# A change to a kernel

A Trainium2 kernel in raw Bass. Each change is traced through the code before it is run; then its result is given, and at the end why.

## The inputs

From the reference program:

~~~python
D_MODEL = 1024
BATCH = 1
SEQ = 512
DEPTH = 2
N_MIXERS = 2
N_GDN_LAYERS = (DEPTH + N_MIXERS - 1) // N_MIXERS
N_MLA_LAYERS = DEPTH // N_MIXERS
GDN_HEADS = 8
GDN_HEAD_DIM = 128
GDN_KEY_DIM = GDN_HEADS * GDN_HEAD_DIM
GDN_VALUE_DIM = GDN_HEADS * GDN_HEAD_DIM
GDN_CONV = 4
GDN_CHUNK = 64
GDN_IN = 2 * GDN_KEY_DIM + 2 * GDN_VALUE_DIM + 2 * GDN_HEADS
MLA_HEADS = 8
MLA_NOPE = 128
MLA_ROPE = 64
MLA_V = 128
MLA_Q_RANK = 384
MLA_KV_RANK = 256
MLA_IN = MLA_Q_RANK + MLA_KV_RANK + MLA_ROPE
ROPE_THETA = 10000.0
Q_BLOCK = 128
D_FF = ((8 * D_MODEL + 3 * 256 - 1) // (3 * 256)) * 256
N_MOD = 6
EPS = 1e-6
CHUNK = 64
MEM_LEN = 256
NEG_INF = -1e30
A_Q_HEADS = 8
A_KV_HEADS = 2
A_HEAD_DIM = 64
A_WINDOW = 128
A_WIN_CHUNKS = A_WINDOW // CHUNK
A_WIDTH = A_Q_HEADS * A_HEAD_DIM
B_HEADS = 4
B_KEY_DIM = 128
B_VAL_DIM = 128
B_WIDTH = B_HEADS * B_VAL_DIM
ROT_BASE = 10000.0
C_WIDTH = D_MODEL
C_CONV = 3
X_HEADS = 4
X_HEAD_DIM = D_MODEL // X_HEADS
ODD_IN = 4 * C_WIDTH
def setup_inputs(seed=0):
    out = dict(first_inputs(seed))
    for name, value in second_inputs(seed + 1).items():
        if name != "x":
            out[name + "_2"] = value
    return out
def setup_inputs(seed=0):
    import zlib
    import numpy as np
    out = dict(_drawn_inputs(seed))
    spreads = {}
    factors = {'gdn_norm_g': 3.212,
     'mla_q_norm_g': 8.0,
     'mla_kv_norm_g': 6.393,
     'e_norm_2': 5.453,
     'e_sink_2': 64.0,
     'o_norm_2': 17.451,
     'o_conv_b_2': 64.0,
     'c_norm_2': 8.0,
     'c_mem_norm_2': 8.0,
     'final_norm_2': 29.912}
    for name, (base, spread) in spreads.items():
        noise = np.random.default_rng([zlib.crc32(name.encode()), seed]).standard_normal(out[name].shape)
        drawn = base * np.exp(spread * noise) if base else spread * noise
        out[name] = __import__('jax').numpy.asarray(drawn.astype(out[name].dtype))
    for name, factor in factors.items():
        out[name] = (out[name] * factor).astype(out[name].dtype)
    return out
~~~

## The kernel

This version passes the check below. Parts that the changes do not touch are left out, as marked.

~~~python
from contextlib import ExitStack, contextmanager
import numpy as np
import concourse.bass as bass
from concourse import mybir
ALU = mybir.AluOpType
ACT = mybir.ActivationFunctionType
AX_X = mybir.AxisListType.X
F32 = mybir.dt.float32
F32R = mybir.dt.float32r
I32 = mybir.dt.int32
P = 128
T = 512
TT = T // P
# ... lines 14 to 24 left out
HALF = 64
TABLES = ["ident", "ones", "upto", "decay_neg", "strict", "causal_neg", "band_neg0", "band_neg1"]
HALF_TABLES = ["ident64"] + [f"level{n}" for n in range(6)]
def tables():
    i = np.arange(P)
    row, col = i[:, None], i[None, :]
# ... lines 31 to 40 left out
    row, col = i[:, None] % HALF, i[None, 0:HALF]
# ... lines 42 to 87 left out
VEC_ROWS = P + sum(n for _, n in VEC_B)
TWO_PI = 2 * np.pi
ADA_ROWS = 2
ADA_HEAD = 8
ADA_LAYER = 6 * D // (ADA_ROWS * P)
# ... lines 93 to 96 left out
class Own:
    def __init__(self, eng, sem):
        self.eng, self.sem, self.base, self.off, self.n = eng, sem, 0, 0, 0
    def __call__(self, ins):
        ins.then_inc(self.sem, 1)
# ... lines 102 to 108 left out
    def each(self, i, per, count, start=0):
# ... lines 110 to 115 left out
def build(nc, a, out):
    ctx = ExitStack()
    with ctx:
        def sb(name, shape, dt=F32):
            return ctx.enter_context(nc.sbuf_tensor(name, shape, dt))
        def sem(name):
            return ctx.enter_context(nc.semaphore(name))
# ... lines 123 to 137 left out
        tb = sb("tb", [P, 2, T])
        yt = sb("yt", [P, T])
        vraw, osq, ors, head_out = yt[:], A[:, 11], A[:, 10], A[:, 11]
        tab = sb("tab", [P, len(TABLES) * P + len(HALF_TABLES) * HALF])
        def table(name):
            if name in HALF_TABLES:
                at = len(TABLES) * P + HALF_TABLES.index(name) * HALF
                return tab[:, at:at + HALF]
            n = TABLES.index(name)
            return tab[:, n * P:(n + 1) * P]
        ident, ones = table("ident"), table("ones")
        vec = sb("vec", [P, 2 * P])
        at, col = 0, {}
        for group, base in ((VEC_A, 0), (VEC_B, P)):
            at = base
            for name, n in group:
                col[name] = vec[:, at:at + n]
                at += n
            assert at <= base + P
# ... lines 157 to 162 left out
        cw = sb("cw", [P, 24, 4])
        tok = sb("tok", [P, 5, TT, 8])
        tmp8 = sb("tmp8", [P, 4, TT, 8])
        inv = sb("inv", [P, 2, TT * HALF])
        Xs, XTs, Ps = inv[:, 0], inv[:, 1], A[:, 12, 0:TT * HALF]
        S = sb("S", [P, 2, P])
        mx, nm, esum, rinv = sb("mx", [P, 2]), sb("nm", [P, 2]), sb("esum", [P, 2]), sb("rinv", [P, 2])
# ... lines 170 to 179 stand in the diff
        r_q, r_g, r_k, r_v, r_tok = (A[:, 3], WIDE[:, 0]), (A[:, 15], WIDE[:, 1]), A[:, 12], A[:, 13], A[:, 14]
        r_masked = (cbc[:, 0:T], cbc[:, T:2 * T])
        def e_slab(i, j):
            name = f"e_w{i}" if i >= 0 else "e_a0"
            return SLAB0[name] + j, USE0[name] // 2 + j // 2
        def r_slab(i, j):
            return e_slab(i, j + (2 if i < 3 else 0))
# ... lines 187 to 202 left out
        yt_ready, yh_ready, y_ready = sem("yt_ready"), sem("yh_ready"), sem("y_ready")
# ... lines 204 to 214 left out
        g = {n: sem("g_" + n) for n in (
            "abT", "ab", "gates", "gsum", "conv", "silu", "sq", "ss", "rn", "rows", "kb", "qn", "dec", "erow", "gram", "ktr",
            "vtr", "xt", "x", "xq", "p_ps", "p", "xp", "tok", "v", "wt_ps", "wt", "v_ps", "vn", "s_ps", "s", "o_ps", "osq", "oss",
            "ors", "gs", "qd", "edec", "zab", "azb", "sp", "eb", "gexp")}
        m = {n: sem("m_" + n) for n in (
            "c", "sq", "ss", "rs", "chi", "clo", "part", "q", "ang", "sin", "kvt", "vtok", "g", "mem")}
        block = ctx.enter_context(nc.Block())
        def slab_view(t, kc, cols=P):
# ... lines 223 to 228 stand in the diff
            return w.rearrange("(k p) (n c) -> n p k c", p=P, c=cols)
        @block.sync
        def _(sp):
            def load(s, src, kc, cols=P):
                if s >= 2:
                    sp.wait_ge(w_split, s - 1)
                sp.dma_start(slab_view(stage[s % 2], kc, cols), src).then_inc(w_loaded[s % 2], 16)
            def load_ada(n):
                if n >= 2:
                    sp.wait_ge(ada_summed, n - 1)
                rows = a["ada_t"][n // ADA_LAYER].rearrange("(n r p) k -> n p r k", p=P, r=ADA_ROWS)
                sp.dma_start(adaw[n % 2], rows[n % ADA_LAYER]).then_inc(ada_loaded[n % 2], 16)
# ... lines 241 to 261 left out
            sp.dma_start(cbc[:], a["c"].broadcast_to((P, D))).then_inc(c_in, 16)
            for n in range(2):
                load_ada(n)
            sp.dma_start(bc8[:, 0, :], a["gdn_a_log"].broadcast_to((P, 8))).then_inc(par_in, 16)
            sp.dma_start(bc8[:, 1, :], a["gdn_dt_bias"].broadcast_to((P, 8))).then_inc(par_in, 16)
            sp.dma_start(bc8[:, 2, :], a["e_sink_2"].broadcast_to((P, 8))).then_inc(par_in, 16)
# ... lines 268 to 333 left out
            rows = out[0].rearrange("(t p) d -> t p d", p=P)
            for t in range(TT):
                sp.wait_ge(scaled_out[t], 1)
                sp.dma_start(rows[t], otok[:, t]).then_inc(out_done, 16)
            sp.wait_ge(out_done, 16 * TT)
        @block.gpsimd
        def _(pool):
            def split(s, n):
# ... lines 342 to 347 left out
                pool.tensor_tensor(low[:, 0:n], raw[:, 0:n], high[:, 0:n].bitcast(F32), ALU.subtract).then_inc(w_split, 1)
# ... lines 349 to 361 left out
        def _(pe):
# ... lines 363 to 366 left out
            def halves(s, kc=KD, cols=P):
                return slab_view(wH[s % WSLOTS], kc, cols), slab_view(wL[s % WSLOTS], kc, cols)
# ... lines 369 to 376 left out
            def slab(s, slot, uses, xh, xl, kc=KD, n=T):
                pe.wait_ge(w_split, s + 1)
                free(slot, uses)
                product(acc[slot], s, xh, xl, kc, n).then_inc(slab_done, 1)
# ... lines 381 to 407 left out
            def turn_over(bank, tiles, width=P):
                for n, tile in enumerate(tiles):
                    mm = pe.transpose(bank[:, n * width:(n + 1) * width], tile, ident)
                return mm
            def norm_squares():
                for k in range(KD):
                    pe.wait_ge(sq_ready, k + 1)
                    pe.matmul(SS[:], ones, sq[:, k % 2, :], start=k == 0, stop=k == KD - 1).then_inc(ss_done, 1)
            def final_squares():
# ... lines 417 to 419 left out
                pe.matmul(B7[:], ones, tb[:, 0, :], start=False, stop=True).then_inc(fss_done, 1)
            def summed_squares(r):
                pe.wait_ge(sq_summed, SUM0[r] + 6)
                pe.matmul(SS[:], ones, sq[:, 1, :], start=True, stop=False).then_inc(ss_done, 1)
                pe.wait_ge(sq_ready, KD * r + KD)
                pe.matmul(SS[:], ones, sq[:, 0, :], start=False, stop=True).then_inc(ss_done, 1)
            def out_turn(k):
# ... lines 427 to 429 left out
                turn_over((B4, B5)[k % 2], [A[:, k, t * P:(t + 1) * P] for t in range(TT)]).then_inc(turned, 1)
# ... lines 431 to 488 left out
            rows = VEC_ROWS - P
            pe.transpose(B3[:, P:VEC_ROWS], A[0:rows, 17, 0:P], ident[0:rows, 0:rows]).then_inc(turned, 1)
            pe.wait_ge(x_in, 16)
            xtok = A[:, 0:8].rearrange("p (t a) c -> p t (a c)", t=TT)
            for k in range(KD):
                if k >= 2:
                    pe.wait_ge(x_ready, k - 1)
                turn_over((B4, B5)[k % 2], [xtok[:, t, k * P:(k + 1) * P] for t in range(TT)]).then_inc(turned, 1)
            norm_squares()
            pe.wait_ge(w_split, 2)
            for k in range(KD):
# ... lines 500 to 502 left out
                pe.matmul(B3[:], h, hL[:, k, :], start=False, stop=False)
                mm = pe.matmul(B3[:], l, hH[:, k, :], start=False, stop=k == KD - 1)
            mm.then_inc(slab_done, 2)
            def gates_of_tokens():
                pe.wait_ge(g["abT"], 1)
                for t in range(TT):
                    mm = pe.transpose(B3[:, 16 * t:16 * t + 16], A[0:16, 12, t * P:(t + 1) * P], ident[0:16, 0:16])
                mm.then_inc(g["ab"], 1)
            def gate_sums():
                pe.wait_ge(g["gates"], 1)
                gflat = tok[:, 4].rearrange("p t h -> p (t h)")
                pe.matmul(B4[:, 0:32], table("upto"), gflat, start=True, stop=True)
                pe.matmul(B4[:, 32:64], ones, gflat, start=True, stop=True).then_inc(g["gsum"], 1)
            q, k_, v, gs0, E, dec, gs1, LT, kdec, XT, ktok, wT, Pm, vn = (A[:, n] for n in range(14))
# ... lines 517 to 521 left out
            def head_squares(i):
                for j, bank in enumerate((B3, B7)):
                    pe.wait_ge(g["sq"], i * 2 + j + 1)
                    pe.matmul(bank[:], ones, sq[:, j, :], start=True, stop=True).then_inc(g["ss"], 1)
            def head_rows(i):
                if i:
                    pe.wait_ge(g["s"], i * 3)
                for t in range(TT):
                    pe.matmul(SS[:, t * P:(t + 1) * P], tok[:, 4, t, i:i + 1].broadcast_to((P, P)), table("upto"), start=True, stop=True)
                for t in range(TT):
                    mm = pe.matmul(B5[:, t * P:(t + 1) * P], tok[:, 1, t, i:i + 1].broadcast_to((P, P)), ident, start=True, stop=True)
                mm.then_inc(g["rows"], 1)
            def head(i, ahead):
# ... lines 535 to 545 stand in the diff
                pe.wait_ge(g["kb"], i + 1)
                for t in range(TT):
                    c = slice(t * P, (t + 1) * P)
                    mm = pe.matmul(B3[:, c], k_[:, c], Pm[:, c], start=True, stop=True)
                mm.then_inc(g["gram"], 1)
                fill(5, 7)
                pe.wait_ge(g["qn"], i + 1)
                if i:
                    pe.wait_ge(g["ors"], i)
                for t in range(TT):
                    c = slice(t * P, (t + 1) * P)
                    mm = pe.matmul(B4[:, c], k_[:, c], q[:, c], start=True, stop=True)
                mm.then_inc(g["gram"], 1)
# ... lines 559 to 578 stand in the diff
                mm.then_inc(g["p_ps"], 1)
                fill(20, 22)
                pe.wait_ge(g["p"], i * 6 + 6)
                pe.wait_ge(g["xt"], i * 7 + 6)
                for t in range(TT):
                    mm = pe.matmul(half_block(B5, t, 0), half_block(Ps, t, 1), own_block(XT, t, 1), start=True, stop=True)
                mm.then_inc(g["xp"], 1)
# ... lines 586 to 588 left out
                for t in range(TT):
                    c = slice(t * P, (t + 1) * P)
                    mm = pe.matmul(B3[:, c], ktok[:, c], XT[:, c], start=True, stop=True)
# ... lines 592 to 594 left out
                for t in range(TT):
                    c = slice(t * P, (t + 1) * P)
                    mm = pe.matmul(B4[:, c], XT[:, c], v[:, c], start=True, stop=t == 0)
                    if t:
                        pe.wait_ge(g["wt"], i + 1)
                        pe.wait_ge(g["s"], i * 3 + t)
                        mm = pe.matmul(B4[:, c], wT[:, c], S[:, t % 2, :], start=False, stop=True)
                    mm.then_inc(g["v_ps"], 1)
                    if t:
                        pe.matmul(B6[:, c], S[:, t % 2, :], E[:, c], start=True, stop=False)
                    fill(24 + t, 25 + t)
                    pe.wait_ge(g["vn"], i * 4 + t + 1)
                    if t < TT - 1:
                        pe.matmul(B5[:, c], kdec[:, c], vn[:, c], start=True, stop=True).then_inc(g["s_ps"], 1)
                    mm = pe.matmul(B6[:, c], vn[:, c], attn[:, c], start=t == 0, stop=True)
# ... lines 610 to 615 left out
                pe.matmul(B4[:], ones, osq, start=True, stop=True).then_inc(g["oss"], 1)
# ... lines 617 to 638 left out
            def attend(base, units, score, widths, pv, fill=None):
                for u in range(units + 2):
                    if u < units:
                        pe.wait_ge(exp_done, base + u + 1)
                        score(u, (B3, B4)[u % 2]).then_inc(sc_ready, 1)
                    if 1 <= u <= units:
# ... lines 645 to 650 left out
                        turn_over((B5, B6)[w % 2], [Pb[:, t * P:(t + 1) * P] for t in range(widths[w])]).then_inc(tr_ready, 1)
# ... lines 652 to 656 left out
            def latent_q(i, n):
# ... lines 658 to 660 left out
                product(acc[n], SLAB0["mla"] + i * 3, cqH, cqL, 3, cols=256, at=P * n).then_inc(slab_done if n else m["part"], 1)
            def latent_pair(i, ahead):
# ... lines 663 to 665 left out
                product(SS, s0 + 1, cqH, cqL, 3).then_inc(slab_done, 1)
                pe.wait_ge(w_split, s0 + 3)
                for n in range(2):
                    free(n, u0 + 1)
                    product(acc[n], s0 + 2, ckH, ckL, 2, cols=512, at=P * n).then_inc(m["part"], 1)
# ... lines 671 to 715 left out
            turn_over(B7, [A[:, 1, t * P:(t + 1) * P] for t in range(TT)]).then_inc(m["kvt"], 1)
# ... lines 717 to 730 left out
            def window_turn(u):
# ... lines 732 to 736 left out
                turn_over(B5, [Pb[:, hh, b * P:(b + 1) * P] for hh in range(2) for b in range(n)]).then_inc(e_tr, 1)
            def window_values(u):
# ... lines 739 to 741 left out
                if t == 0:
                    pe.wait_ge(m["vtok"], 1)
                    if i:
                        pe.wait_ge(yt_ready, 8 + 2 * i - 1)
                for b in range(n):
                    for hh in range(2):
                        at = (t - n + 1 + b) * P + 64 * (i // 2)
# ... lines 749 to 751 left out
            def ret_turn(j):
# ... lines 753 to 755 left out
                turn_over(SS, [r_v[:, t * P:(t + 1) * P] for t in range(TT)]).then_inc(r_vt, 1)
# ... lines 757 to 764 left out
            def ret_values(j, t):
                if t == 0 and j:
                    pe.wait_ge(yt_ready, 8 + 2 * j)
# ... lines 768 to 770 left out
            def ret_squares(j):
                pe.wait_ge(r_osq, j + 1)
                pe.matmul(SS[:], ones, sq[:, 0, :], start=True, stop=True).then_inc(r_oss, 1)
            def e_window(i):
                cuts = (4, 4, 4) if i < 3 else (3, 3, 2)
                j, at = i - 1, 0
# ... lines 777 to 779 left out
                for t in range(TT):
                    u = i * TT + t
                    window_scores(u)
                    at = fill(cuts[0])
# ... lines 784 to 790 left out
                    at = fill(cuts[1])
# ... lines 792 to 800 left out
                    at = fill(cuts[2])
# ... lines 802 to 901 left out
        def _(act):
# ... lines 903 to 918 left out
            def rstd_of(r, out=rstd[:]):
                inv_sqrt(ss_done, SS0[r + 1], out, SS[:], 1.0 / D).then_inc(rstd_ready, 1)
# ... lines 921 to 950 left out
            def high_y(n, chunk, src=None):
                if src is None:
                    act.wait_ge(yt_ready, n - YT_SKIP[0] + 1)
# ... lines 954 to 956 left out
            def copy_sum(b, s, out, func=ACT.Copy, n=T, wait=slab_done):
# ... lines 958 to 960 left out
                act.activation(out, acc[b][:, 0:n], func).then_inc(taken[b], 1)
# ... lines 962 to 964 left out
            def memory_rows(r):
# ... lines 966 to 973 left out
                for t in range(2):
                    ins = act.activation(mtok[:, t], mtok[:, t], ACT.Copy, scale=mss[:, 2 + t:3 + t])
                ins.then_inc(m["mem"], 1)
# ... lines 977 to 996 left out
            for k in range(KD):
                act.wait_ge(turned, k + 2)
                act.activation(xT[:, k, :], (B4, B5)[k % 2][:], ACT.Copy).then_inc(x_ready, 1)
# ... lines 1000 to 1016 left out
            q, k_, v, gs0, E, dec, gs1, LT, kdec, XT, ktok, wT, Pm, vn = (A[:, n] for n in range(14))
            gs, attn = (gs0, gs1), dec
            pads = A[:, 14:18].rearrange("p a c -> p (a c)")[:, 0:3 * 516].rearrange("p (n c) -> p n c", n=3)
            def head_sum(i, j):
# ... lines 1021 to 1023 left out
                if i:
                    act.wait_ge(*((g["qd"], i), (g["ktr"], i), (g["vtr"], i))[j])
                act.activation(row, acc[b][:], ACT.Copy, scale=cw[:, j * 8 + i, 3:4]).then_inc(taken[b], 1)
# ... lines 1027 to 1033 left out
            def head_rnorms(i):
                for j, (bank, times) in enumerate(((B3, 1.0), (B7, P ** -0.5))):
                    inv_sqrt(g["ss"], i * 2 + j + 1, tb[:, j, :], bank[:], 1.0, times, load=False).then_inc(g["rn"], 1)
            def head_gate(i):
                copy_sum(1, SLAB0["gdn"] + i * 4 + 3, gs[i % 2])
            def head_start(i):
# ... lines 1040 to 1042 left out
                act.activation(E, SS[:], ACT.Exp).then_inc(g["erow"], 1)
            def head_end(i):
                inv_sqrt(g["oss"], i + 1, ors, B4[:], 1.0 / P, load=False).then_inc(g["ors"], 1)
                act.wait_ge(yt_ready, i + 1)
                high_y(i, i, head_out)
            def head(i, ahead):
# ... lines 1049 to 1057 left out
                act.activation(wT, B3[:], ACT.Copy, scale=-1.0).then_inc(g["wt"], 1)
                for t in range(TT):
                    c = slice(t * P, (t + 1) * P)
                    act.wait_ge(g["v_ps"], i * 4 + t + 1)
                    act.activation(vn[:, c], B4[:, c], ACT.Copy).then_inc(g["vn"], 1)
# ... lines 1063 to 1074 left out
                act.activation(osq, B6[:], ACT.Square).then_inc(g["osq"], 1)
# ... lines 1076 to 1097 left out
            act.dma_start(A[:, 11].bitcast(I32), a["positions"].broadcast_to((P, T))).then_inc(wide_in, 16)
            act.dma_start(WIDE[:, 2:8], a["wide"].rearrange("p (a c) -> p a c", c=T)).then_inc(wide_in, 16)
# ... lines 1100 to 1107 left out
            inv_sqrt(m["ss"], 3, tb[:, 0, :], B3[:], 1.0 / 384).then_inc(m["rs"], 1)
            inv_sqrt(m["ss"], 5, tb[:, 1, :], B4[:], 1.0 / 256, load=False).then_inc(m["rs"], 1)
# ... lines 1110 to 1113 left out
            def attend(base, units, scale, widths, pt=None):
                for u in range(units + 1):
# ... lines 1116 to 1121 left out
                    if u >= 1:
# ... lines 1123 to 1125 left out
                        if pt is None:
                            act.wait_ge(pv_done, base + w + 1)
                            act.activation(A[:, PT[w % 2], 0:n], (B5, B6)[w % 2][:, 0:n], ACT.Copy).then_inc(pt_ready, 1)
# ... lines 1129 to 1152 left out
            act.activation(A[:, 2], B7[:], ACT.Copy).then_inc(m["vtok"], 1)
# ... lines 1154 to 1165 left out
            def window_copy(u):
# ... lines 1167 to 1170 left out
                act.activation(A[:, PT[u % 2], 0:n], B5[:, 0:n], ACT.Copy).then_inc(e_pt, 1)
# ... lines 1172 to 1177 left out
            def ret_norm(j):
                act.wait_ge(r_pv, j * 4 + 4)
                act.activation(sq[:, 0, :], B6[:], ACT.Square).then_inc(r_osq, 1)
                inv_sqrt(r_oss, j + 1, tb[:, 1, :], SS[:], 1.0 / P, load=False).then_inc(r_ors, 1)
                high_y(17 + 2 * j, 4 + j)
            def e_window(i):
# ... lines 1184 to 1205 left out
                if i < 4:
                    act.wait_ge(r_vt, i + 1)
                    act.activation(r_tok, SS[:], ACT.Copy).then_inc(r_vtok, 1)
# ... lines 1209 to 1248 left out
            inv_sqrt(ss_done, SS0[9], mss[:, 0:TT], SS[:, 0:TT], 1.0 / D, load=False).then_inc(rstd_ready, 1)
# ... lines 1250 to 1253 left out
        def _(dve):
# ... lines 1255 to 1259 left out
            def tiles(t):
                return t.rearrange("p (t c) -> p t c", c=P)
            def on_tiles(t, width=P):
                return t.unsqueeze(1).broadcast_to((P, TT, width))
            def ada_sum(n, rows=range(ADA_ROWS)):
                if 0 in rows:
                    dve.wait_ge(ada_loaded[n % 2], (n // 2 + 1) * 16)
                for row in rows:
                    at, w = n * ADA_ROWS + row, adaw[n % 2][:, row]
                    ins = dve.tensor_tensor_reduce(out=w, in0=w, in1=cbc[:], scale=1.0, scalar=vec[:, at:at + 1], op0=ALU.mult,
                                                   op1=ALU.add, accum_out=modT[:, at:at + 1])
                if ADA_ROWS - 1 in rows:
                    ins.then_inc(ada_summed, 1)
            def gain_of(n, gain, at):
                dve.wait_ge(ada_summed, (at + 8) // ADA_ROWS)
                own(dve.scalar_tensor_tensor(out=gainA[:, n], in0=modT[:, at:at + 8], scalar=1.0, in1=gain,
                                             op0=ALU.add, op1=ALU.mult))
            def norm(which, gain, shift):
# ... lines 1278 to 1283 left out
                def low(k, j):
                    dve.wait_ge(hh_ready, 8 * n + k + 1)
                    dve.scalar_tensor_tensor(out=hL[:, k, :], in0=tn[j][:], scalar=shift[:, k:k + 1],
                                             in1=hH[:, k, :].bitcast(F32), op0=ALU.add, op1=ALU.subtract).then_inc(h_ready, 1)
# ... lines 1288 to 1297 left out
            def residual(name, gate, r=None, gain=None, norm=None, final=False):
# ... lines 1299 to 1311 left out
                for k in range(KD):
# ... lines 1313 to 1315 left out
                    if gain is not None:
# ... lines 1317 to 1319 left out
                        dve.scalar_tensor_tensor(out=hL[:, k, :], in0=xT[:, k, :], scalar=gain[:, k:k + 1],
                                                 in1=hH[:, k, :].bitcast(F32), op0=ALU.mult, op1=ALU.subtract).then_inc(h_ready, 1)
# ... lines 1322 to 1326 left out
            def low_y(n, chunk, src=None):
                dve.wait_ge(yh_ready, n + 1)
                dve.tensor_tensor(yL[:, chunk, :], yt[:] if src is None else src, yH[:, chunk, :].bitcast(F32),
                                  ALU.subtract).then_inc(y_ready, 1)
                dve.wait_ge(y_ready, n + 1)
            def memory_low(r, n):
                dve.wait_ge(x_memhi, r * 8 + 2 * n + 2)
                for k in range(2):
                    f = 2 * n + k
                    dve.scalar_tensor_tensor(out=memL[:, f], in0=(B3, B7)[n % 2][:, k * MEM:(k + 1) * MEM],
                                             scalar=col[f"cm{r}"][:, f:f + 1], in1=memH[:, f].bitcast(F32),
                                             op0=ALU.mult, op1=ALU.subtract).then_inc(x_memt, 1)
            def ffn(f):
                for part, (k0, n) in enumerate(PARTS):
                    s0, u0 = SLAB0[f"f{f}{part}up"], USE0[f"f{f}{part}up"] // 2
                    for i in range(n):
# ... lines 1343 to 1348 left out
                        dve.tensor_tensor(A[:, 1], acc[1][:], A[:, 0], ALU.mult).then_inc(taken[1], 1)
                        dve.wait_ge(sil_ready, done)
                        dve.tensor_tensor(uL[:, i, :], A[:, 1], uH[:, i, :].bitcast(F32), ALU.subtract).then_inc(u_ready, 1)
# ... lines 1352 to 1361 left out
            dve.tensor_copy(vec[:, 0:VEC_ROWS], B3[:, 0:VEC_ROWS]).then_inc(vec_ready, 1)
# ... lines 1363 to 1371 left out
            dve.tensor_copy(A[0:16, 12], B3[0:16, :]).then_inc(g["abT"], 1)
            dve.wait_ge(par_in, 64)
            dve.wait_ge(g["ab"], 1)
            own(dve.tensor_tensor(tmp8[:, 1], ab[:, :, 0:8], bc8[:, 1, :].unsqueeze(1).broadcast_to((P, TT, 8)), ALU.add))
# ... lines 1376 to 1386 left out
            dve.scalar_tensor_tensor(out=tok[:, 4], in0=tmp8[:, 1], scalar=-1.0,
                                     in1=bc8[:, 0, :].unsqueeze(1).broadcast_to((P, TT, 8)),
                                     op0=ALU.mult, op1=ALU.mult).then_inc(g["gates"], 1)
            dve.wait_ge(g["gexp"], 1)
            own(dve.tensor_copy(tok[:, 0], B4[:, 0:32].rearrange("p (t h) -> p t h", h=8)))
            own.settle()
            dve.tensor_tensor(tok[:, 3], B4[:, 32:64].rearrange("p (t h) -> p t h", h=8), tok[:, 0], ALU.subtract)\
               .then_inc(g["zab"], 2)
            dve.wait_ge(g["gexp"], 2)
            own(dve.tensor_tensor(tok[:, 2], tok[:, 1], tmp8[:, 0], ALU.mult))
            pads = A[:, 14:18].rearrange("p a c -> p (a c)")[:, 0:3 * 516].rearrange("p (n c) -> p n c", n=3)
            own(dve.memset(pads[:, :, 0:3], 0.0))
            own.settle()
            q, k_, v, gs0, E, dec, gs1, LT, kdec, XT, ktok, wT, Pm, vn = (A[:, n] for n in range(14))
            gs, attn = (gs0, gs1), dec
# ... lines 1402 to 1407 stand in the diff
                row = (q, k_, vraw)[j]
                if 2 in taps:
                    dve.wait_ge(taken[j % 2], USE0["gdn"] // 2 + i * 2 + j // 2 + 2)
                for tap in taps:
                    own.settle()
                    ins = dve.scalar_tensor_tensor(out=row, in0=pads[:, j, tap:tap + T], scalar=cw[:, j * 8 + i, tap:tap + 1],
                                                   in1=row, op0=ALU.mult, op1=ALU.add)
                    own(ins) if tap else ins.then_inc(g["conv"], 1)
            def head_start(i):
                dve.wait_ge(g["rows"], i + 1)
                for t in range(TT):
                    c = slice(t * P, (t + 1) * P)
                    ins = dve.scalar_tensor_tensor(out=dec[:, c], in0=SS[:, c], scalar=tok[:, 0, t, i:i + 1], in1=table("decay_neg"),
                                                   op0=ALU.subtract, op1=ALU.add)
                ins.then_inc(g["dec"], 1)
# ... lines 1423 to 1425 left out
                dve.tensor_tensor(Pm, B5[:], k_, ALU.mult).then_inc(g["kb"], 1)
                dve.wait_ge(g["rn"], i * 2 + 2)
                dve.tensor_tensor(q, q, tb[:, 1, :], ALU.mult).then_inc(g["qn"], 1)
            def head_end(i):
                dve.wait_ge(g["ors"], i + 1)
                dve.wait_ge(g["gs"], i + 1)
                own(dve.scalar_tensor_tensor(out=vn, in0=B6[:], scalar=col["gdn_norm"], in1=ors, op0=ALU.mult, op1=ALU.mult))
                own.settle()
                dve.tensor_tensor(head_out, vn, gs[i % 2], ALU.mult).then_inc(yt_ready, 1)
            def ada_rows(i):
                for r in range(3 * i, 3 * i + 3):
                    ada_sum(ADA_HEAD + r // 2, (r % 2,))
            def head(i, ahead):
                dve.wait_ge(g["edec"], i + 1)
                dve.wait_ge(g["gram"], i * 2 + 1)
# ... lines 1441 to 1448 stand in the diff
                dve.wait_ge(g["erow"], i + 1)
                own(dve.tensor_copy(gl[:, 0:TT], tiles(E)[:, :, P - 1]))
                if i:
# ... lines 1452 to 1458 stand in the diff
                    low_y(i - 1, i - 1, head_out)
                dve.wait_ge(g["qn"], i + 1)
                own.settle()
                def kv_scaled(out, bank, n):
                    return dve.tensor_tensor(tiles(out), tiles(bank[:]), per_tile(tok[:, n, :, i]), ALU.mult)
                def between(n):
                    if n == 1:
                        dve.wait_ge(g["ktr"], i + 1)
                        kv_scaled(ktok, B7, 2).then_inc(g["tok"], 1)
                    elif n == 2:
# ... lines 1469 to 1475 stand in the diff
                        conv(i + 1, 1, (2,))
                def below(n):
                    if n == 1:
                        own(kv_scaled(kdec, B7, 3))
                    elif n == 4 and ahead:
                        conv(i + 1, 0, (0,))
                    elif n == 5 and ahead:
# ... lines 1483 to 1503 stand in the diff
                dve.wait_ge(g["p_ps"], i * 6 + 6)
                dve.tensor_copy(Ps[HALF:P], B3[HALF:P, 0:TT * HALF]).then_inc(g["p"], 1)
                if ahead:
                    conv(i + 1, 1, (0,))
                dve.wait_ge(g["xp"], i * 7 + 7)
                dve.tensor_scalar(tiles(XT)[0:HALF, :, HALF:P], halves(B5[0:HALF, 0:TT * HALF]), -1.0, None, ALU.mult).then_inc(g["xt"], 1)
                own.settle()
                for t in range(TT - 1):
                    c = slice(t * P, (t + 1) * P)
                    dve.wait_ge(g["s_ps"], i * 3 + t + 1)
                    if t == 0:
                        ins = dve.tensor_copy(S[:, 1, :], B5[:, c])
                    else:
                        dve.wait_ge(g["s"], i * 3 + t)
                        ins = dve.scalar_tensor_tensor(out=S[:, (t + 1) % 2, :], in0=S[:, t % 2, :], scalar=gl[:, t:t + 1],
                                                       in1=B5[:, c], op0=ALU.mult, op1=ALU.add)
                    ins.then_inc(g["s"], 1)
# ... lines 1521 to 1566 left out
            def rotate(out, turned_part, bank, cos, sin, width, done):
                own(dve.tensor_tensor(out, bank[:], cos, ALU.mult))
                for p0 in range(0, P, width):
                    to = p0 + width if p0 // width % 2 == 0 else p0 - width
                    ins = dve.tensor_tensor(turned_part[to:to + width, :], bank[p0:p0 + width, :], sin[p0:p0 + width, :], ALU.mult)
# ... lines 1572 to 1574 left out
            rotate(yt[:], A[:, 17], acc[1], WIDE[:, 0], WIDE[:, 1], 32, lambda ins: ins.then_inc(taken[1], 1))
# ... lines 1576 to 1579 left out
            for j in range(5):
# ... lines 1581 to 1585 left out
                dve.tensor_tensor(hL[:, j, :], A[:, j], hH[:, j, :].bitcast(F32), ALU.subtract).then_inc(m["clo"], 1)
# ... lines 1587 to 1631 left out
            def window_max(u):
# ... lines 1633 to 1635 left out
                first = TABLES.index("band_neg1" if t == 0 else "band_neg0") * P
# ... lines 1637 to 1646 left out
            def window_scale(u):
# ... lines 1648 to 1654 left out
                dve.tensor_tensor(Pb, Pb, ers[:, b].unsqueeze(2).broadcast_to((P, 2, n)), ALU.mult).then_inc(e_pn, 1)
            def window_y(i):
                dve.wait_ge(e_pv, i * TT + TT)
                dve.wait_ge(e_sil, i + 1)
                dve.tensor_tensor(yt[:], B7[:], e_g[i % 2], ALU.mult).then_inc(yt_ready, 1)
            def ret_rotate(i, j):
                s, u = r_slab(i, j)
                dve.wait_ge(slab_done, s + 1)
                rotate((r_q[i % 2], r_k)[j], tb[:, 0, :], acc[j], WIDE[:, 2], WIDE[:, 3], 64, lambda ins: ins.then_inc(taken[j], 1))
# ... lines 1664 to 1669 left out
            def ret_mask(j, t):
# ... lines 1671 to 1674 left out
                dve.tensor_tensor(r_masked[t % 2][:, 0:n], SS[:, 0:n], WIDE[:, 4 + j, 0:n], ALU.mult).then_inc(r_scm, 1)
            def ret_y(j):
# ... lines 1677 to 1680 left out
                dve.tensor_tensor(yt[:], yt[:], r_g[j % 2], ALU.mult).then_inc(yt_ready, 1)
# ... lines 1682 to 1743 left out
            def cross(r):
                def values(s):
                    for c in range(2):
                        dve.wait_ge(slab_done, s + c + 1)
                        dve.tensor_copy(A[:, 4, c * MEM:(c + 1) * MEM], acc[c][:, 0:MEM]).then_inc(taken[c], 1)
# ... lines 1749 to 1754 left out
                def turn(i):
# ... lines 1756 to 1759 left out
                    dve.tensor_copy(A[:, 3], B7[:]).then_inc(x_vtok, 1)
# ... lines 1761 to 1772 left out
            for i in range(0, 8):
# ... lines 1774 to 1778 left out
                dve.tensor_tensor(pads[:, 0, 2:2 + T], acc[0][:], A[:, 1], ALU.mult).then_inc(taken[0], 1)
# ... lines 1780 to 1793 left out
                dve.tensor_tensor(yt[:], A[:, 4], A[:, 2], ALU.mult).then_inc(yt_ready, 1)
# ... lines 1795 to 1851 left out
~~~

## The check

Each version is built for the chip and then run in the instruction-level simulator with its race detector on. The run must end, and the outputs must be finite and agree with the reference within bounds. A version can fail by a data race, a semaphore race, a deadlock, NaN or inf, wrong values, a read of memory that it has not written, or a refusal by the build. The simulator fills memory that was never written with NaN and refuses most reads of bytes that still belong to an earlier tile.

## Change 1, to the kernel above

~~~diff
--- before.py
+++ after.py
@@ -170,10 +170,11 @@
         mss = sb("mss", [P, 4])
         emx, enm, esk, ers = (sb(n, [P, 2, 2]) for n in ("emx", "enm", "esk", "ers"))
         chunk_decay = sb("chunk_decay", [P, 8])
-        banks = [ctx.enter_context(nc.psum_tensor(f"bank{n}", [P, T], F32)) for n in range(3)]
-        B34 = ctx.enter_context(nc.psum_tensor("bank34", [P, 2, T], F32))
-        B5, B6, B7 = (ctx.enter_context(nc.psum_tensor(f"bank{n}", [P, T], F32)) for n in (5, 6, 7))
-        acc, SS, B3, B4 = banks[:2], banks[2], B34[:, 0], B34[:, 1]
+        acc = [ctx.enter_context(nc.psum_tensor(f"bank{n}", [P, T], F32)) for n in range(2)]
+        mid = ctx.enter_context(nc.psum_tensor("mid", [P, 5, T], F32))
+        B7 = ctx.enter_context(nc.psum_tensor("bank7", [P, T], F32))
+        SS, B3, B4, B6, B5 = (mid[:, n] for n in range(5))
+        B34, B56 = mid[:, 1:3], mid[:, 3:5]
         rstd, tn = B6, (B4, B5)
         late, late2 = A[:, 17], A[:, 16]
         e_q, e_g, e_k, e_v = (A[:, 6], A[:, 0]), (A[:, 7], A[:, 1]), (A[:, 4], A[:, 5]), A[:, 2]
@@ -223,6 +224,8 @@
             return t[:, 0:kc * cols].rearrange("p (k c) -> p k c", k=kc)
         def own_block(t, tile, b):
             return t[HALF * b:HALF * b + HALF, tile * P + HALF * b:tile * P + HALF * b + HALF]
+        def pair_block(first, tile, b):
+            return mid[HALF * b:HALF * b + HALF, first + tile % 2, tile // 2 * HALF:(tile // 2 + 1) * HALF]
         def half_block(t, tile, b):
             return t[HALF * b:HALF * b + HALF, tile * HALF:(tile + 1) * HALF]
         def by_cols(w, cols=P):
@@ -535,11 +538,18 @@
                 def fill(*chunks):
                     if ahead:
                         head_sums(i + 1, range(*chunks))
-                def blocks(bank, lhs, left, rhs, right, bs=(0, 1)):
+                def blocks(out, lhs, left, rhs, right, take, put, bs=(0, 1)):
                     for t in range(TT):
                         for b in bs:
-                            mm = pe.matmul(half_block(bank, t, b), left(lhs, t, b), right(rhs, t, b), start=True, stop=True)
+                            at = b ^ (t % 2 & take)
+                            mm = pe.matmul(out(t, b ^ (t % 2 & put)), left(lhs, t, at), right(rhs, t, at), start=True, stop=True)
                     return mm
+                def first_two(t, b):
+                    return pair_block(0, t, b)
+                def next_two(t, b):
+                    return pair_block(2, t, b)
+                def last_one(t, b):
+                    return half_block(B5, t, b)
                 def on_ident(rhs, t, b):
                     return rhs[HALF * b:HALF * b + HALF, HALF * b:HALF * b + HALF]
                 fill(0, 5)
@@ -559,20 +569,21 @@
                 turn_over(B7, [k_[:, t * P:(t + 1) * P] for t in range(TT)]).then_inc(g["ktr"], 1)
                 fill(7, 8)
                 pe.wait_ge(g["xt"], i * 7 + 1)
-                blocks(B5, XTs, half_block, ident, on_ident).then_inc(g["xp"], 1)
+                pe.wait_ge(g["erow"], i + 1)
+                blocks(first_two, XTs, half_block, ident, on_ident, 1, 0).then_inc(g["xp"], 1)
                 fill(8, 10)
                 for n in range(1, 6):
                     pe.wait_ge(g["x"], i * 6 + n)
-                    blocks(B3, LT, own_block, Xs, half_block).then_inc(g["p_ps"], 1)
+                    blocks(first_two, LT, own_block, Xs, half_block, 0, 1).then_inc(g["p_ps"], 1)
                     fill(8 + 2 * n, 10 + 2 * n)
-                    if n == 2:
-                        if i:
-                            pe.wait_ge(yt_ready, i)
-                        turn_over(B6, [vraw[:, t * P:(t + 1) * P] for t in range(TT)]).then_inc(g["vtr"], 1)
+                    if n == 1 and i:
+                        pe.wait_ge(yt_ready, i)
                     pe.wait_ge(g["p"], i * 6 + n)
                     pe.wait_ge(g["xt"], i * 7 + n)
-                    blocks(B4, XTs, half_block, Ps, half_block, (0, 1) if n < 5 else (0,)).then_inc(g["xq"], 1)
-                    blocks(B5, Ps, half_block, XTs, half_block).then_inc(g["xp"], 1)
+                    blocks(next_two, XTs, half_block, Ps, half_block, 1, 0, (0, 1) if n < 5 else (0,)).then_inc(g["xq"], 1)
+                    blocks(last_one, Ps, half_block, XTs, half_block, 1, 1).then_inc(g["xp"], 1)
+                    if n == 2:
+                        turn_over(B7, [vraw[:, t * P:(t + 1) * P] for t in range(TT)]).then_inc(g["vtr"], 1)
                 pe.wait_ge(g["x"], i * 6 + 6)
                 for t in range(TT):
                     mm = pe.matmul(half_block(B3, t, 1), LT[0:HALF, t * P + HALF:(t + 1) * P], half_block(Xs, t, 0), start=True, stop=True)
@@ -1402,6 +1413,10 @@
             gl = chunk_decay
             def halves(t):
                 return t.rearrange("p (t c) -> p t c", c=HALF)
+            def by_parity(t):
+                return t.rearrange("p (h s c) -> p s h c", s=2, c=HALF)
+            def two_banks(first):
+                return mid[:, first:first + 2, 0:TT // 2 * HALF].rearrange("p s (h c) -> p s h c", c=HALF)
             own(dve.memset(tiles(XT)[HALF:P, :, 0:HALF], 0.0))
             own.settle()
             def conv(i, j, taps):
@@ -1441,8 +1456,10 @@
                 own(dve.tensor_tensor(LT, B3[:], dec, ALU.mult))
                 own.settle()
                 for b in range(2):
-                    r = slice(HALF * b, HALF * b + HALF)
-                    own(dve.tensor_tensor(halves(XTs)[r], tiles(LT)[r, :, r], on_tiles(table("level0"), HALF)[r], ALU.mult))
+                    r, other = slice(HALF * b, HALF * b + HALF), slice(HALF * (1 - b), HALF * (1 - b) + HALF)
+                    for odd, to in ((0, r), (1, other)):
+                        own(dve.tensor_tensor(halves(XTs)[to, odd::2], tiles(LT)[r, odd::2, r],
+                                              on_tiles(table("level0"), HALF)[r, odd::2], ALU.mult))
                 own.settle()
                 dve.tensor_tensor(halves(XTs), on_tiles(table("ident64"), HALF), halves(XTs), ALU.subtract).then_inc(g["xt"], 1)
                 own(dve.tensor_tensor(tiles(LT), tiles(LT), on_tiles(table("strict")), ALU.mult))
@@ -1452,7 +1469,7 @@
                     head_end(i - 1)
                 own.settle()
                 dve.wait_ge(g["xp"], i * 7 + 1)
-                dve.tensor_copy(Xs, B5[:, 0:TT * HALF]).then_inc(g["x"], 1)
+                dve.tensor_copy(by_parity(Xs), two_banks(0)).then_inc(g["x"], 1)
                 dve.wait_ge(g["gram"], i * 2 + 2)
                 own(dve.tensor_tensor(attn, B4[:], dec, ALU.mult))
                 if i:
@@ -1469,7 +1486,7 @@
                         dve.tensor_tensor(E, E, q, ALU.mult).then_inc(g["qd"], 1)
                     elif n == 3:
                         dve.wait_ge(g["vtr"], i + 1)
-                        kv_scaled(v, B6, 1).then_inc(g["v"], 1)
+                        kv_scaled(v, B7, 1).then_inc(g["v"], 1)
                     elif n == 4 and ahead:
                         conv(i + 1, 0, (2, 1))
                     elif n == 5 and ahead:
@@ -1483,21 +1500,23 @@
                         conv(i + 1, 1, (1,))
                 for n in range(1, 6):
                     dve.wait_ge(g["p_ps"], i * 6 + n)
-                    dve.tensor_tensor(halves(Ps), halves(B3[:, 0:TT * HALF]), on_tiles(table(f"level{n}"), HALF), ALU.mult)\
-                       .then_inc(g["p"], 1)
+                    level = table(f"level{n}").unsqueeze(1).unsqueeze(1).broadcast_to((P, 2, TT // 2, HALF))
+                    dve.tensor_tensor(by_parity(Ps), two_banks(0), level, ALU.mult).then_inc(g["p"], 1)
                     between(n)
                     rows = slice(0, P if n < 5 else HALF)
                     dve.wait_ge(g["x"], i * 6 + n)
                     dve.wait_ge(g["xq"], i * 5 + n)
-                    dve.tensor_tensor(Xs[rows], Xs[rows], B4[rows, 0:TT * HALF], ALU.subtract).then_inc(g["x"], 1)
+                    dve.tensor_tensor(by_parity(Xs)[rows], by_parity(Xs)[rows], two_banks(2)[rows], ALU.subtract).then_inc(g["x"], 1)
                     dve.wait_ge(g["xt"], i * 7 + n)
                     dve.wait_ge(g["xp"], i * 7 + n + 1)
                     if n < 5:
                         dve.tensor_tensor(XTs, XTs, B5[:, 0:TT * HALF], ALU.subtract).then_inc(g["xt"], 1)
                     else:
                         for b in range(2):
-                            r = slice(HALF * b, HALF * b + HALF)
-                            ins = own(dve.tensor_tensor(tiles(XT)[r, :, r], halves(XTs)[r], halves(B5[:, 0:TT * HALF])[r], ALU.subtract))
+                            r, other = slice(HALF * b, HALF * b + HALF), slice(HALF * (1 - b), HALF * (1 - b) + HALF)
+                            for odd, at in ((0, r), (1, other)):
+                                own(dve.tensor_tensor(tiles(XT)[r, odd::2, r], halves(XTs)[at, odd::2],
+                                                      halves(B5[:, 0:TT * HALF])[at, odd::2], ALU.subtract))
                         own.settle()
                         dve.sem_inc(g["xt"], 1)
                     below(n)
~~~

### Trace

1. The hunks, in order.
- PSUM: `mid` holds five banks. SS, B3, B4, B6, B5 are mid[0] to mid[4]. `B34 = mid[:, 1:3]` and `B56 = mid[:, 3:5]`.
- `pair_block(first, tile, b)`: partitions 64b onward, bank first + tile%2, columns (tile//2)*64.
- PE `blocks` gains `take` and `put`, which swap partition halves for odd tiles. `first_two` writes SS/B3, `next_two` writes B4/B6, `last_one` writes B5.
- PE head: a new wait on g["erow"]. The `yt_ready` wait moves to n == 1. The vraw transpose moves from B6 to B7, after the n == 2 blocks.
- DVE helpers `by_parity` and `two_banks`.
- DVE XTs build: odd tiles are written to the other half.
- The Xs copy reads `two_banks(0)`.
- `kv_scaled(v, B7, 1)`.
- DVE loop: Ps comes from `two_banks(0)`, Xs from `two_banks(2)`, and the final XT reads odd tiles from the other half.

2. PSUM space: 2 + 5 + 1 banks of [P, 512] fp32 make 8 banks, as before. B34 still pairs B3 with B4. B56 is not used in the printed lines.

3. Layout. XTs and Ps are stored with halves swapped for odd t. Xs and LT are stored plain.
- First blocks, take 1, put 0, t=1, b=0: at=1 reads the swapped XTs half 1, which is logical block 0, and the output lands in half 0. Xs is plain.
- LT·Xs, take 0, put 1, t=1, b=0: it reads half 0 and writes half 1, so Ps is swapped. The half tables use `row % HALF`, so both halves of `level{n}` match.
- XTs·Ps, take 1, put 0: swapped inputs give a plain output, subtracted from plain Xs. At n=5, t=1, b=0 it reads at=1 and writes half 0, matching `rows` 0:64.
- Ps·XTs, take 1, put 1: swapped input, swapped output in B5, subtracted from swapped XTs.
- `by_parity` maps tile 2h+s to index [s, h]. `two_banks` has bank s, column block h, and `pair_block` puts tile t at bank t%2, block t//2. Tile 3 is s=1, h=1 on both sides.
The arithmetic keeps its meaning.

4. Operand legality on DVE. The XTs build has both SBUF inputs at `r` and the output at `other`. The final XT has its SBUF input XTs and its PSUM input B5 both at `at`, with the output at `r`. The Trainium skill, "VectorE: DVE Perf Modes", says the back end refuses differing start partitions among SBUF inputs, and none differ here. A 64-partition output shift already occurs in `rotate` with width 64. The patterns have three free dimensions, and each instruction has one PSUM input. Matmul operands share their start partition `at`.

5. Row tiles sharing a bank. The Trainium skill, "PSUM — Partial Sum Buffer", warns that two TensorE writes from different row tiles of one tiling mode into one bank × quadrant collide.
- First blocks: SS half 0 gets t=0 and t=2, both rows 0. B3 half 0 gets t=1 and t=3, both rows 64.
- LT·Xs: B3 half 1 gets rows 0 twice, and B3 half 0 gets rows 64 twice.
- `last_one`: the output half equals `at`.
- Between calls B3 half 0 goes from rows 64 to rows 64, and B3 half 1 from rows 0 to rows 0.
Each bank half keeps one row tile within the loop.

6. New writes into SS and B3 by the first blocks. ScalarE's `E = exp(SS)` is covered by `pe.wait_ge(g["erow"], i + 1)`. DVE's read of SS for `dec` and its read `LT = B3 * dec` precede the g["xt"] increment, and PE waits `g["xt"], i * 7 + 1`. The LT read is followed by `own.settle()`. Later SS/B3 writes at trip n wait g["x"] i*6+n, raised after the Ps read of trip n-1. That Ps read also raised g["p"], which PE waited on in that trip. This suspicion closes.

7. New writes into B6 by `next_two`, from n=1. The previous head's B6 is read by `head_end(i - 1)`, which ends in `then_inc(yt_ready, 1)` after a settle. PE waits `yt_ready, i` at n == 1, before `next_two`. ScalarE's `osq` read of B6 precedes g["oss"], g["ors"] and so `head_end`. Can that wait hang? `head_end(i - 1)` stands before the Xs copy on DVE, and PE has already waited on that copy through g["x"]. No cycle arises.

8. The vraw transpose into B7. Before the change it went to B6, and B7 held the k transpose until `head_squares(i + 1)`. B7 has two DVE readers:
- `kv_scaled(ktok, B7, 2).then_inc(g["tok"], 1)` in `between(1)`.
- `own(kv_scaled(kdec, B7, 3))` in `below(1)`.
DVE order around them: Ps (p=1), ktok, Xs (x=2), XTs (xt=2), kdec with an `own` increment, then wait p_ps 2, Ps (p=2), `E * q`.
PE at n=2, i=0, waits g["x"] 2, g["p"] 2 and g["xt"] 2, then issues `next_two`, `last_one` and the transpose. The last DVE event it waits on is p=2, the Ps product directly after kdec. No `own.settle()` is printed between kdec and that product, and `between(2)` has none.

9. Does p=2 cover the kdec read? The passing code tests the same shape of order. There `Xs - B4` and `XTs - B5` each have their own wait, and the B3 read of Ps is covered by p. One case has no direct wait: `attn = B4 * dec` is followed by `own.settle()`, so it is explicit too. The kernel thus settles the `own` read of `attn` before reuse, and here it does not. The Trainium skill, "PSUM — Partial Sum Buffer", states that the VectorE queue is strict FIFO and that an increment attached to an engine instruction fires on its completion. kdec's access to B7 is a read, consumed in the pipe before the following instruction finishes. The Ps product at n=2 therefore completes after kdec has read B7, and p=2 orders the transpose after both readers. A detector that counts only direct increments might still flag this pair.

10. The v read: `dve.wait_ge(g["vtr"], i + 1)` precedes `kv_scaled(v, B7, 1)` at n=3, and PE raises vtr before its n=3 wait on g["x"], so there is no cycle. The next B7 write is `head_squares(i + 1)`, waiting on g["sq"]; its position is left out. Its chain runs through `conv(i + 1, 1, (0,))`, which follows n=3 on DVE.

11. vraw and the moved wait. vraw is `yt` and `head_out` is A[:, 11], so the earlier `yt_ready` wait guarded B6, not vraw. The transpose now issues later than before, so vraw's producer is no less complete. The next overwrite of vraw waits on g["vtr"] in `head_sum`.

12. `own` count. The XTs build adds 2 `own` calls per head, and the final XT adds 2. `own.settle()` appears to follow the running count, though its body is left out. `dve.sem_inc(g["xt"], 1)` still follows the settle, so g["xt"] keeps 7 per head.

13. After the loop. The B3 half 1 matmul waits g["x"] i*6+6. It reads plain Xs half 0 and LT rows 0, the same row tile as the last writer of B3 half 1. The copy into `Ps[HALF:P]` is plain and meets the plain XT. `head_rows(i + 1)` rewrites SS after g["s"], long after the n=5 read of SS.

14. Weighing. Layout, legality, counts and bank rules hold. The riskiest new access is the vraw transpose into B7 against the kdec read of B7. It is ordered by `pe.wait_ge(g["p"], i * 6 + n)` at n=2 through the in-order VectorE queue. The version is expected to pass, with a data race on B7 as the remaining risk.

Verdict before the run: it passes the check (chance of passing: 66 in 100).

### Result

The version passed the check. It also gave the right result on a Trainium2 chip.

## Why change 1 passed

A near version failed with a data race:

~~~text
PsumBankConflict: PSUM bank conflict (core 0): PE WRITE(bank5) and the earlier PE WRITE(bank5) both use PSUM bank 5, partitions 0-31, and nothing orders them: the earlier instruction is PE instruction #215 and engine PE is only synchronized with PE instructions through #197. PSUM collision: two Tensor Engine matmuls from different row tiles (stationary operands at SBUF partitions 0 and 64, tiling mode 64x64) write the same PSUM bank quadrant (partitions 0-63 and 0-63) without ordering. The PE array runs different row tiles of one tiling mode concurrently; on trn2 this is NRT error 1004 (PSUM_COLLISION) at 4 or more fp32 columns per matmul and silently wrong sums at 1-2 columns.
[cut]
~~~

From that version to this one (the hunks that bear on the fault; 4 others are left out):

~~~diff
--- before.py
+++ after.py
@@ -171,8 +171,9 @@
         emx, enm, esk, ers = (sb(n, [P, 2, 2]) for n in ("emx", "enm", "esk", "ers"))
         chunk_decay = sb("chunk_decay", [P, 8])
-        banks = [ctx.enter_context(nc.psum_tensor(f"bank{n}", [P, T], F32)) for n in range(3)]
-        B34 = ctx.enter_context(nc.psum_tensor("bank34", [P, 2, T], F32))
-        B5, B6, B7 = (ctx.enter_context(nc.psum_tensor(f"bank{n}", [P, T], F32)) for n in (5, 6, 7))
-        acc, SS, B3, B4 = banks[:2], banks[2], B34[:, 0], B34[:, 1]
+        acc = [ctx.enter_context(nc.psum_tensor(f"bank{n}", [P, T], F32)) for n in range(2)]
+        mid = ctx.enter_context(nc.psum_tensor("mid", [P, 5, T], F32))
+        B7 = ctx.enter_context(nc.psum_tensor("bank7", [P, T], F32))
+        SS, B3, B4, B6, B5 = (mid[:, n] for n in range(5))
+        B34, B56 = mid[:, 1:3], mid[:, 3:5]
         rstd, tn = B6, (B4, B5)
         late, late2 = A[:, 17], A[:, 16]
@@ -224,4 +225,6 @@
         def own_block(t, tile, b):
             return t[HALF * b:HALF * b + HALF, tile * P + HALF * b:tile * P + HALF * b + HALF]
+        def pair_block(first, tile, b):
+            return mid[HALF * b:HALF * b + HALF, first + tile % 2, tile // 2 * HALF:(tile // 2 + 1) * HALF]
         def half_block(t, tile, b):
             return t[HALF * b:HALF * b + HALF, tile * HALF:(tile + 1) * HALF]
@@ -536,11 +539,16 @@
                     if ahead:
                         head_sums(i + 1, range(*chunks))
-                def blocks(bank, lhs, left, rhs, right, take, put, bs=(0, 1)):
+                def blocks(out, lhs, left, rhs, right, take, put, bs=(0, 1)):
                     for t in range(TT):
                         for b in bs:
                             at = b ^ (t % 2 & take)
-                            mm = pe.matmul(half_block(bank, t, b ^ (t % 2 & put)), left(lhs, t, at), right(rhs, t, at),
-                                           start=True, stop=True)
+                            mm = pe.matmul(out(t, b ^ (t % 2 & put)), left(lhs, t, at), right(rhs, t, at), start=True, stop=True)
                     return mm
+                def first_two(t, b):
+                    return pair_block(0, t, b)
+                def next_two(t, b):
+                    return pair_block(2, t, b)
+                def last_one(t, b):
+                    return half_block(B5, t, b)
                 def on_ident(rhs, t, b):
                     return rhs[HALF * b:HALF * b + HALF, HALF * b:HALF * b + HALF]
@@ -562,18 +570,19 @@
                 fill(7, 8)
                 pe.wait_ge(g["xt"], i * 7 + 1)
-                blocks(B5, XTs, half_block, ident, on_ident, 1, 0).then_inc(g["xp"], 1)
+                pe.wait_ge(g["erow"], i + 1)
+                blocks(first_two, XTs, half_block, ident, on_ident, 1, 0).then_inc(g["xp"], 1)
                 fill(8, 10)
                 for n in range(1, 6):
                     pe.wait_ge(g["x"], i * 6 + n)
-                    blocks(B3, LT, own_block, Xs, half_block, 0, 1).then_inc(g["p_ps"], 1)
+                    blocks(first_two, LT, own_block, Xs, half_block, 0, 1).then_inc(g["p_ps"], 1)
                     fill(8 + 2 * n, 10 + 2 * n)
-                    if n == 2:
-                        if i:
-                            pe.wait_ge(yt_ready, i)
-                        turn_over(B6, [vraw[:, t * P:(t + 1) * P] for t in range(TT)]).then_inc(g["vtr"], 1)
+                    if n == 1 and i:
+                        pe.wait_ge(yt_ready, i)
                     pe.wait_ge(g["p"], i * 6 + n)
                     pe.wait_ge(g["xt"], i * 7 + n)
-                    blocks(B4, XTs, half_block, Ps, half_block, 1, 0, (0, 1) if n < 5 else (0,)).then_inc(g["xq"], 1)
-                    blocks(B5, Ps, half_block, XTs, half_block, 1, 1).then_inc(g["xp"], 1)
+                    blocks(next_two, XTs, half_block, Ps, half_block, 1, 0, (0, 1) if n < 5 else (0,)).then_inc(g["xq"], 1)
+                    blocks(last_one, Ps, half_block, XTs, half_block, 1, 1).then_inc(g["xp"], 1)
+                    if n == 2:
+                        turn_over(B7, [vraw[:, t * P:(t + 1) * P] for t in range(TT)]).then_inc(g["vtr"], 1)
                 pe.wait_ge(g["x"], i * 6 + 6)
                 for t in range(TT):
~~~

The risk was the half swap in `blocks`: `at = b ^ (t % 2 & take)` picks the row tile and `b ^ (t % 2 & put)` picks the output half. Where take differs from put, odd tiles send the other row tile into a half.

The rule stands in the message and in the Trainium skill, "PSUM — Partial Sum Buffer", and the two agree: TensorE writes from different row tiles of one tiling mode into one bank × quadrant collide unless they are ordered.

The near version ran `blocks(B5, XTs, half_block, ident, on_ident, 1, 0)`. There t=0, b=0 writes partitions 0-63 from operand partition 0, and t=1, b=0 writes partitions 0-63 from operand partition 64, with no wait between them. That is likely the pair reported on bank5. Its B3 and B4 calls have the same shape; the message shown does not report them.

This version routes those calls through `pair_block`, whose `first + tile % 2` puts even tiles in SS or B4 and odd tiles in B3 or B6. Each half of a bank then sees one row tile. `last_one` stays on B5 because take and put are both 1. In the kernel before the change `blocks` had no swap, so in its calls the output half always equalled the operand half.

The trace in hindsight. Step 5 decided it, with correct row-tile counts. It skipped `next_two`, which holds by the same parity split. Step 14 ranked B7 as riskiest, while the near version failed on row tiles.

Step 4 is false twice. "Each instruction has one PSUM input": the XTs build has none, since LT and the table are in SBUF. "Three free dimensions": the `odd::2` patterns have two.

The doubt in step 9, kdec's read of B7 covered only by g["p"], is settled for the detector, which raised nothing. Steps 8 and 10 rested on left-out lines for the place of `head_squares` and the g["sq"] chain. Step 12 guessed at the body of `own.settle()`.

To carry over. When a change lets a 64-row matmul write a partition half other than the one its operands start in, list for each bank and half the operand start partition of every unordered matmul. Two different starts of one tiling mode in one bank quadrant collide even at disjoint columns.
